# A change to a kernel

A Trainium2 kernel in raw Bass. Each change is traced through the code before it is run; then its result is given, and at the end why.

## The inputs

From the reference program:

~~~python
D_MODEL = 2048
BATCH = 1
SEQ = 512
DEPTH = 1
DEC_BATCH = 8
DEC_SEQ = 8
PAST_LEN = 2048
PAGE_SIZE = 128
MIX_WIDTH = D_MODEL
ATTN_WIDTH = MIX_WIDTH // 2
CONV_DIM = MIX_WIDTH - ATTN_WIDTH
HEAD_DIM = 64
N_HEADS = ATTN_WIDTH // HEAD_DIM
KV_HEADS = 4
Q_PER_KV = N_HEADS // KV_HEADS
KV_WIDTH = KV_HEADS * HEAD_DIM
N_BRANCH = 3
BLOCK = 64
N_SEL = 16
WINDOW = 512
CONV_W = 3
D_FF = 4 * D_MODEL
ALPHA = (2.0 * DEPTH) ** 0.25
BETA = (8.0 * DEPTH) ** -0.25
LN_EPS = 1e-5
Q_BLOCK = 32
NEG = -1e30
FORCED_SCORE = 1e9
PROJ_SPLITS = (ATTN_WIDTH, 2 * KV_WIDTH, 2 * KV_WIDTH, 2 * KV_WIDTH, N_HEADS * N_BRANCH, CONV_DIM, CONV_DIM, CONV_DIM)
PROJ_WIDTH = sum(PROJ_SPLITS)
kernel_name = 'nsa_shortconv_hymba_deepnorm_step'
_drawn_inputs = setup_inputs
def setup_inputs(seed: int = 0) -> dict:
    key = jax.random.key(seed)
    ks = jax.random.split(key, 20)
    nrm = jax.random.normal
    f32 = jnp.float32
    n_pages = PAST_LEN // PAGE_SIZE
    n_pool = (DEC_BATCH * n_pages * 5) // 4
    win_buf = min(WINDOW, PAST_LEN)
    page_table = jax.random.permutation(ks[6], n_pool)[:DEC_BATCH * n_pages].reshape(DEC_BATCH, n_pages).astype(jnp.int32)
    return {
        'x_prompt': nrm(ks[0], (BATCH, SEQ, D_MODEL), f32),
        'x_sample': nrm(ks[1], (DEC_BATCH, DEC_SEQ, D_MODEL), f32),
        'cache_cmp': nrm(ks[2], (DEPTH, n_pool, PAGE_SIZE, 2, KV_HEADS, HEAD_DIM), f32),
        'cache_slc': nrm(ks[3], (DEPTH, n_pool, PAGE_SIZE, 2, KV_HEADS, HEAD_DIM), f32),
        'cache_win': nrm(ks[4], (DEPTH, DEC_BATCH, win_buf, 2, KV_HEADS, HEAD_DIM), f32),
        'state_conv': nrm(ks[5], (DEPTH, DEC_BATCH, CONV_W - 1, CONV_DIM), f32),
        'page_table': page_table,
        'w_in': nrm(ks[7], (DEPTH, D_MODEL, PROJ_WIDTH), f32) * D_MODEL ** -0.5,
        'w_cmp_k': (1.0 + 0.1 * nrm(ks[8], (DEPTH, BLOCK, HEAD_DIM), f32)) / BLOCK,
        'w_cmp_v': (1.0 + 0.1 * nrm(ks[9], (DEPTH, BLOCK, HEAD_DIM), f32)) / BLOCK,
        'conv_w': nrm(ks[10], (DEPTH, CONV_W, CONV_DIM), f32) * CONV_W ** -0.5,
        'w_out': nrm(ks[11], (DEPTH, MIX_WIDTH, D_MODEL), f32) * (MIX_WIDTH ** -0.5 * BETA),
        'ln1_g': 1.0 + 0.02 * nrm(ks[12], (DEPTH, D_MODEL), f32),
        'ln1_b': 0.02 * nrm(ks[13], (DEPTH, D_MODEL), f32),
        'w_mlp1': nrm(ks[14], (DEPTH, D_MODEL, D_FF), f32) * D_MODEL ** -0.5,
        'w_mlp2': nrm(ks[15], (DEPTH, D_FF, D_MODEL), f32) * (D_FF ** -0.5 * BETA),
        'ln2_g': 1.0 + 0.02 * nrm(ks[16], (DEPTH, D_MODEL), f32),
        'ln2_b': 0.02 * nrm(ks[17], (DEPTH, D_MODEL), f32),
    }
def setup_inputs(seed=0):
    import zlib
    import numpy as np
    out = dict(_drawn_inputs(seed))
    spreads = {}
    factors = {'cache_cmp': 6.808,
     'cache_slc': 5.639,
     'w_cmp_k': 8.0,
     'w_cmp_v': 8.0,
     'ln1_g': 2.784,
     'ln1_b': 2.677,
     'ln2_g': 2.906,
     'ln2_b': 2.826}
    for name, (base, spread) in spreads.items():
        noise = np.random.default_rng([zlib.crc32(name.encode()), seed]).standard_normal(out[name].shape)
        drawn = base * np.exp(spread * noise) if base else spread * noise
        out[name] = jnp.asarray(drawn.astype(out[name].dtype))
    for name, factor in factors.items():
        out[name] = (out[name] * factor).astype(out[name].dtype)
    return out
~~~

## The kernel

This version passes the check below. Parts that the changes do not touch are left out, as marked.

~~~python
from contextlib import ExitStack
import numpy as np
import concourse.bass as bass
from concourse import mybir
ALU = mybir.AluOpType
ACT = mybir.ActivationFunctionType
AX = mybir.AxisListType
F32 = mybir.dt.float32
F32R = mybir.dt.float32r
I32 = mybir.dt.int32
U32 = mybir.dt.uint32
P = 128
D = 2048
TP = 512
NB, TS = 8, 8
TN = NB * TS
T = TP + TN
# ... lines 18 to 21 left out
PAST = PAGE * NPAGE
WIN = 512
HD = 64
G, R = 4, 4
BLK = 64
NBLK = PAST // BLK
PBLK = TP // BLK
# ... lines 29 to 33 left out
NEG = -1e30
SCALE = HD ** -0.5
ALPHA = 2.0 ** 0.25
KT = D // P
PT_TOK = TP // P
C_Q, C_KV, C_G, C_XIN = 0, 1024, 2560, 2608
C_BG, C_CG = C_XIN + CONV, C_XIN + 2 * CONV
NG = 3 * G * R
NKV = 12
KV_CMP, KV_SLC, KV_WIN = 0, 4, 8
# ... lines 44 to 46 left out
S_Q = S_CONV + 3 * NCONV
S_KV = S_Q + 8
S_OUT = S_KV + NKV
# ... lines 50 to 68 left out
        self.eng, self.sem, self.n, self.loop = eng, sem, 0, 0
# ... lines 70 to 73 left out
    def wait(self):
        self.eng.wait_ge(self.sem, self.loop + self.n)
# ... lines 76 to 86 left out
def build(nc, x_prompt, x_sample, cache_cmp, cache_slc, cache_win, state_conv, page_table, w_in, w_cmp_k,
# ... lines 88 to 91 left out
    with ctx:
        def sem(name):
            return ctx.enter_context(nc.semaphore(name))
        base = -(-nc.sbuf_base // 64) * 64
        W0 = base
        A0 = W0 + 6 * 8192
        B0 = A0 + 2 * KT * T * 4
        C0 = B0 + (8 + NKV) * T * 4
        K0 = C0 + KT * T * 4
        fixed = [K0]
        def at(name, offset, shape, dt=F32):
            return nc.alloc_sbuf_tensor_at(name, shape, dt, offset=offset)
# ... lines 104 to 118 left out
        q_t = at("q_t", B0, [P, R, 2, T])
        kv_t = at("kv_t", B0 + 8 * T * 4, [P, NKV, T])
        mix = at("mix", C0, [P, KT, T])
        xin = at("xin", C0, [P, T])
# ... lines 123 to 135 stand in the diff
        grp_of = at("grp_of", W0 + 47136, [P, G])
        pair_of = at("pair_of", W0 + 47168, [P, 2 * R * 2])
        before = at("before", W0 + 47232, [P, TS])
        gn = at("gn", W0 + 47264, [P, PT_TOK, NG])
        gs = at("gs", W0 + 48032, [P, 3, NB])
# ... lines 141 to 144 left out
        X0 = W0 + 52288
        tri = at("tri", C0 + 4736, [P, P // TS, TS])
        gexp = at("gexp", C0 + 5248, [NG, 3, P])
# ... lines 148 to 171 stand in the diff
        pq = [at(f"pq{i}", X0 + 24576 + 2048 * i, [P, TP]) for i in range(2)]
        pst = [at(f"pst{i}", X0 + 28672 + 64 * i, [P, 3, 2]) for i in range(4)]
        NS_COLS = PAST + TS + WIN + TS
# ... lines 175 to 200 left out
        ident = const("ident", [P, P])
# ... lines 202 to 218 left out
        ps = ctx.enter_context(nc.psum_tensor("ps", [P, 8, 512], F32))
        def banks(a, n, cols):
            return ps[:, a:a + n, 0:cols]
        def flat(a, cols, rows=P):
            return ps[0:rows, a:a + 2, :].rearrange("p b c -> p (b c)")[:, 0:cols]
# ... lines 224 to 228 left out
        s_par = sem("s_par")
        s_x = [sem(f"s_x{t}") for t in range(PT_TOK + 1)]
        s_asked, s_wcmp, s_pt, s_idx = sem("s_asked"), sem("s_wcmp"), sem("s_pt"), sem("s_idx")
        s_const = sem("s_const")
        s_w = [sem(f"s_w{i}") for i in range(2)]
        s_hi, s_lo, s_gemm, s_acc = sem("s_hi"), sem("s_lo"), sem("s_gemm"), sem("s_acc")
        s_tr = sem("s_tr")
        s_pre = sem("s_pre")
        s_xhi, s_xlo, s_xsave, s_small = sem("s_xhi"), sem("s_xlo"), sem("s_xsave"), sem("s_small")
        s_gath = [sem(f"s_gath{i}") for i in range(2)]
        s_idx1, s_gfree, s_part, s_sel, s_cmpv = sem("s_idx1"), sem("s_gfree"), sem("s_part"), sem("s_sel"), sem("s_cmpv")
        s_gate = sem("s_gate")
# ... lines 241 to 246 stand in the diff
        s_sg = [sem(f"s_sg{i}") for i in range(4)]
        s_wb, s_vn = [sem(f"s_wb{i}") for i in range(2)], [sem(f"s_vn{i}") for i in range(2)]
        t_i, t_qb, t_kt, t_ke, t_qk, t_se, t_mx, t_ex, t_sc, t_pt, t_pe, t_pv, t_of = (sem(n) for n in
            ("t_i", "t_qb", "t_kt", "t_ke", "t_qk", "t_se", "t_mx", "t_ex", "t_sc", "t_pt", "t_pe", "t_pv", "t_of"))
        t_oc, t_ot = sem("t_oc"), sem("t_ot")
        s_mhi, s_mlo = sem("s_mhi"), sem("s_mlo")
        s_xr = [sem(f"s_xr{i}") for i in range(XR)]
        l_mean, l_sub, l_sq, l_acc, l_eps, l_sd, l_mul, l_aff, l_lo = (sem(n) for n in
            ("l_mean", "l_sub", "l_sq", "l_acc", "l_eps", "l_sd", "l_mul", "l_aff", "l_lo"))
        l_sum, l_rep, s_pick = sem("l_sum"), sem("l_rep"), sem("s_pick")
        f_rl, f_f, f_h, f_l = sem("f_rl"), sem("f_f"), sem("f_h"), sem("f_l")
        o_tr, o_cp = sem("o_tr"), [sem(f"o_cp{i}") for i in range(2)]
        s_dve, s_pool = sem("s_dve"), sem("s_pool")
        s_zlT, s_zlv, s_zout, s_out = sem("s_zlT"), sem("s_zlv"), sem("s_zout"), sem("s_out")
        block = ctx.enter_context(nc.Block())
        def times_cmp(v, m):
            rows = gath[v][:, :, m * G * HD:(m + 1) * G * HD].rearrange("p j (g d) -> p j g d", g=G)
# ... lines 264 to 391 left out
        def _(pool):
            pc = Chain(pool, s_pool)
# ... lines 394 to 423 left out
            def cmp_gather(i, v):
# ... lines 425 to 428 left out
                pool.sem_inc(s_asked, 1)
# ... lines 430 to 432 left out
            with pool.Fori(0, NGATH // 2) as i:
                for v in range(2):
                    cmp_gather(i, v)
# ... lines 436 to 442 stand in the diff
                                       base=0, pattern=[[-TS, P // TS], [0, TS]], channel_multiplier=1))
            for br in range(3):
                pc(nc.gpsimd.affine_select(out=gexp[:, br, :].rearrange("c (h t) -> c h t", t=TS),
# ... lines 446 to 450 left out
            pc.wait()
            pc(nc.gpsimd.affine_select(out=tri[:, :, :], in_=tri[:, :, :], compare_op=ALU.is_ge, fill=0.0,
                                       base=-1, pattern=[[TS, P // TS], [1, TS]], channel_multiplier=-1))
# ... lines 454 to 462 stand in the diff
            pc(nc.gpsimd.affine_select(out=causal[:, :], in_=causal[:, :], compare_op=ALU.is_ge, fill=NEG,
                                       base=TP - P, pattern=[[-1, 2 * TP - P]], channel_multiplier=1))
            pc.wait()
            pool.sem_inc(s_mask, 1)
            def seq_q(h, i):
                pool.wait_ge(t_qk, 6 * h + 6 + 12 * i)
                nc.gpsimd.tensor_copy(sq_[h][:, :, :], qbd[:, bass.ds(2 * i + h, 1), :, :].rearrange("p b a n -> p (b a) n")).then_inc(t_qb, 1)
            def seq_gather(h, i):
                for hh in range(2):
                    pool.wait_ge(t_pv, 6 * h + 2 * hh + 2 + 12 * i)
                    nc.gpsimd.tensor_copy(idx1[2 * h + hh][:, :], idx[:, bass.ds(4 * i + 2 * h + hh, 1)]).then_inc(t_i, 1)
                    pool.wait_ge(t_i, 2 * h + hh + 1 + 4 * i)
                    pool.sem_inc(s_asked, 1)
# ... lines 476 to 482 stand in the diff
            seq_q(0, 0)
            seq_q(1, 0)
# ... lines 485 to 489 left out
        def split_hi(act, s, pairs=0):
            act.wait_ge(s_w[s % 2], raw_in(s, pairs))
            act.wait_ge(s_gemm, s + 1 + 2 * pairs)
            nc.scalar.activation(w_hi[s % 2][:, :], w_raw[s % 2][:, :], ACT.Copy).then_inc(s_hi, 1)
        def split_lo(dve, s, pairs=0):
            dve.wait_ge(s_hi, s + 1 + 2 * pairs)
            nc.vector.tensor_tensor(w_lo[s % 2][:, :], w_raw[s % 2][:, :], w_hi[s % 2][:, :].bitcast(F32),
                                    ALU.subtract).then_inc(s_lo, 1)
        def acc(s):
            return banks(2 * (s % 2), 2, TH)
        def y_copy(eng, n):
            q, t = n // (PT_TOK + 1), n % (PT_TOK + 1)
            rows = P if t < PT_TOK else TN
# ... lines 503 to 509 left out
        def _(act):
# ... lines 511 to 516 left out
            for m in range(4):
                act.dma_start(w_rows[:, m * HD:(m + 1) * HD], (w_cmp_k, w_cmp_v)[m // 2][0]).then_inc(s_wr, 16)
            def x_high(t):
                n = P if t < PT_TOK else TN
                for q in range(4):
                    act.wait_ge(s_tr, 4 * t + q + 1)
                    src = ps[:, 4 * (t % 2) + q, :].rearrange("p (k c) -> p k c", c=P)[:, :, 0:n]
                    nc.scalar.activation(x_hi[:, 4 * q:4 * q + 4, t * P:t * P + n], src, ACT.Copy).then_inc(s_xhi, 1)
            for t in range(PT_TOK + 1):
                if t == PT_TOK - 1:
                    split_hi(act, S_GATE)
                x_high(t)
# ... lines 529 to 556 stand in the diff
                for br in range(2):
                    last = nc.scalar.activation(pS[u % 4][:, br, 0:n], pS[u % 4][:, br, 0:n], ACT.Exp,
                                                bias=st[:, 0, br:br + 1], scale=-1.0, accum_out=st[:, 1, br:br + 1])
                last.then_inc(s_ex, 1)
            def p_q(a, r):
                nc.scalar.activation(pq[a][:, :], q_t[:, bass.ds(r, 1), a, 0:TP].rearrange("p r t -> p (r t)"), ACT.Copy, scale=SCALE).then_inc(s_q, 1)
            def p_act(r, last):
                for u in range(16):
# ... lines 565 to 567 left out
                    nc.scalar.activation(pT[u % 3][:, 0:2 * nk, :].rearrange("p x q -> p (x q)"), flat(4, 2 * nk * P), ACT.Copy).then_inc(s_pe, 1)
                    if u + 2 < 16 or not last:
                        p_exp(u + 2, r)
                    if u in (7, 13) and not last:
# ... lines 572 to 578 stand in the diff
            p_exp(1, 0)
            with act.Fori(0, R - 1) as r:
                p_act(r, False)
            p_act(R - 1, True)
            def k_copy(h, i, c):
# ... lines 584 to 586 left out
                nc.scalar.activation(kT[kp][:, :, :], banks(2 * kp, 2, 512), ACT.Copy).then_inc(t_ke, 1)
# ... lines 588 to 593 left out
            def p_copy(h, i, g):
                act.wait_ge(t_pt, 12 + 6 * h + g + 1 + 12 * i)
                act.wait_ge(t_pv, 6 * h + g + 7 + 12 * i)
                bank = 5 + 2 * (g % 2)
# ... lines 598 to 681 left out
        def _(dve):
# ... lines 683 to 750 left out
            def conv_y(s, it, c):
# ... lines 752 to 761 left out
                dve.sem_inc(s_acc, 1)
            def compress(i, v):
# ... lines 764 to 772 left out
                fold_rows(v % 2, 1, part[v % 2][:, :].unsqueeze(1)).then_inc(s_part, 1)
                dve.wait_ge(s_part, v + 1 + 4 * i)
# ... lines 775 to 782 stand in the diff
                for u in range(6):
                    s, c = S_CONV + u, 2 * i + u // 3
# ... lines 785 to 797 left out
            def keep(dst, s, it):
                done(s, it)
                nc.vector.tensor_copy(dst.rearrange("p (h t) -> p h t", h=2), acc(s)).then_inc(s_acc, 1)
# ... lines 801 to 805 left out
            nc.vector.tensor_copy(zl_rows[:, :], flat(4, CONV, 2 + 2 * NB)).then_inc(s_zlv, 1)
            def keep_pair(i):
                for u in range(2):
                    keep(kv_t[:, bass.ds(2 * i + u, 1), :].rearrange("p r t -> p (r t)"), S_KV + u, 2 * i)
                    split_lo(dve, S_KV + u + 2, i)
            for m in range(2):
                keep_pair(m)
                dve.wait_ge(s_acc, 2 + S_KV + 2 * m + 2)
                rows = kv_t[:, KV_CMP + 2 * m:KV_CMP + 2 * m + 2, 0:TP].rearrange("p a (n l) -> p a n l", l=BLK)
                dc(nc.vector.tensor_tensor(tmp[:, :, :, :], rows, wt[:, m, :].unsqueeze(1).unsqueeze(1).broadcast_to([P, 2, PBLK, BLK]), ALU.mult))
# ... lines 816 to 916 stand in the diff
                dc.wait()
            each(lambda b, row: nc.vector.max(m8[:, b, :], row))
# ... lines 919 to 922 left out
            each(lambda b, row: nc.vector.match_replace(row, m5[:, b, :], row, -2.0))
            dc(nc.vector.tensor_scalar(mb[:, :, :], vals[:, :, 0:NBLK], -1.5, NEG, ALU.is_gt, ALU.mult))
# ... lines 925 to 938 stand in the diff
                st, n = pst[u % 4], (UNIT_TILE[u % 8] + 1) * P
                dve.wait_ge(s_qk, u + 2 + 16 * r)
# ... lines 941 to 990 left out
            def k_part_max(h, i, c):
                dve.wait_ge(t_se, 1 + 6 * h + c + 1 + 12 * i)
                parts = (((PAST, TS, 4), (PAST + TS + WIN, TS, 6)) if c == 5 else ((PAST + TS, WIN, 5),) if c == 4 else ((c * 512, 512, c),))
# ... lines 994 to 1013 left out
            def s_out_add(h, i):
                dve.wait_ge(t_ot, h + 1 + 2 * i)
                for gl in range(2):
                    half = slice(gl * HD, (gl + 1) * HD)
# ... lines 1018 to 1156 left out
        def _(pe):
# ... lines 1158 to 1182 left out
            def gemm(s, it, acts, kts=KT, tiles=1, n=P, ready=None, before=0):
                pe.wait_ge(s_lo, s + 1 + it)
                pe.wait_ge(s_acc, s + 1 + it)
                hi, lo = w_hi[s % 2], w_lo[s % 2]
                a_hi, a_lo = acts
                for j in range(tiles):
                    out = banks(2 * (s % 2) + 4 * j, 2, TH)
                    for k in range(kts):
                        if ready is not None and j == 0:
                            pe.wait_ge(ready, before + k + 1)
                        at_ = (k * tiles + j) * n
                        for m, (w, x) in enumerate(((hi, a_hi), (hi, a_lo), (lo, a_hi))):
                            for h in range(2):
                                last = nc.tensor.matmul(out[:, h, :], w[:, at_:at_ + n], x[:, k, h * TH:(h + 1) * TH],
                                                        start=(k == 0 and m == 0), stop=(k == kts - 1 and m == 2))
                last.then_inc(s_gemm, 1)
            pe.wait_ge(s_xlo, XU)
            x_parts = (x_hi, x_lo)
# ... lines 1201 to 1215 left out
            with pe.Fori(0, R) as i:
                for u in range(2):
                    gemm(S_Q + u, 2 * i, x_parts)
            pe.wait_ge(s_cmpv, 2 + NB)
# ... lines 1220 to 1231 stand in the diff
                for m in range(NKV):
# ... lines 1233 to 1288 stand in the diff
                if j % 4 == 0:
                    pe.wait_ge(s_q, j // 4 + 1 + 2 * r)
                pe.wait_ge(s_mx, 2 * j + 2 + 16 * r)
                for br, kv in enumerate((KV_SLC, KV_WIN)):
                    for gl in range(2):
                        half = slice(gl * HD, (gl + 1) * HD)
# ... lines 1295 to 1305 left out
            def p_pv(j, r):
# ... lines 1307 to 1311 left out
                for x in range(2 * nk):
                    br, kt = x // nk, x % nk
                    for gl in range(2):
                        v0 = ((KV_SLC, KV_WIN)[br] + 2 + a) * P + gl * HD
                        last = nc.tensor.matmul(ps[gl * HD:(gl + 1) * HD, 6 + a, i * P:(i + 1) * P], kvn[:, kt, v0:v0 + HD],
# ... lines 1317 to 1323 stand in the diff
            pe.sem_inc(s_pt_, 4)
            pe.sem_inc(s_pv, 2)
            def p_pe(r, last):
# ... lines 1327 to 1350 left out
            def k_qk(h, i, c):
# ... lines 1352 to 1356 left out
                for m in range(1 if c < 5 else 2):
                    for a in range(2):
                        rows = slice(a * HD, (a + 1) * HD)
# ... lines 1360 to 1365 left out
            def s_turn(h, i, g):
                pe.wait_ge(t_sc, 6 * h + g + 1 + 12 * i)
                pe.wait_ge(t_pe, 6 * h + g + 1 + 12 * i)
                bank = 5 + 2 * (g % 2)
# ... lines 1370 to 1495 left out
~~~

## The check

Each version is built for the chip and then run in the instruction-level simulator with its race detector on. The run must end, and the outputs must be finite and agree with the reference within bounds. A version can fail by a data race, a semaphore race, a deadlock, NaN or inf, wrong values, a read of memory that it has not written, or a refusal by the build. The simulator fills memory that was never written with NaN and refuses most reads of bytes that still belong to an earlier tile. The race detector takes semaphore waits and drains, with what follows from them, as order. Queue order serves between TensorE's matmuls and transposes, except in the row-tile case below; on another engine it does not order a compute instruction's write after an earlier compute instruction's read, whatever the distance. It also counts as data races, when nothing orders them, two engines on one PSUM bank and 32-partition quadrant, reads included; two matmuls from different row tiles of one tiling mode into one bank and quadrant; and two Pool instructions in which different Q7 cores both read or both write the same 16 partitions, the cores being counted from each operand's start partition. A wait on an engine's compute instruction covers its earlier compute instructions. Most reads of SBUF or PSUM bytes last written under another tensor's name are refused, padding included.

## Change 1, to the kernel above

~~~diff
--- before.py
+++ after.py
@@ -123,13 +123,12 @@
         ZW = 2 + TP + NB * (2 + TS)
         zpad = at("zpad", C0 + 2304, [P, ZW])
         fir = at("fir", C0 + 4736, [P, ZW])
-        cmp_t0 = at("cmp_t0", C0 + 7168, [P, NB, 4, NBLK])
+        cmp_t0 = at("cmp_t0", C0 + 7168, [P, 4, NB, NBLK])
         gates0 = at("gates0", C0 + 11264, [P, T])
         st_in = at("st_in", B0 + 40960, [2 * NB, CONV])
         zl_rows = at("zl_rows", C0, [2 + 2 * NB, CONV])
         kvn = at("kvn", W0, [P, PT_TOK + 1, NKV * P])
         qbd = at("qbd", W0 + 30720, [P, NB, 2, P])
-        cmp_t = at("cmp_t", W0 + 38912, [P, NB, 4, NBLK])
         causal = at("causal", W0 + 43008, [P, 2 * TP - P])
         same = at("same", W0 + 46592, [P, P])
         tok_of = at("tok_of", W0 + 47104, [P, TS])
@@ -148,24 +147,27 @@
         gtmp = at("gtmp", X0 + 2048, [P, 3, TN])
         tmp = at("tmp", C0 + 13568, [P, 2, PBLK, BLK])
         kc = at("kc", C0 + 7040, [P, 4, PBLK])
-        kbd = at("kbd", C0 + 6784, [P, 2, 2 * PBLK])
+        kst = at("kst", C0 + 4096, [P, 2, 32])
+        st1 = at("st1", C0 + 4352, [P, PT_TOK * 16])
+        scT = at("scT", C0 + 13568, [P, TP])
+        sc = at("sc", C0 + 15616, [P, PT_TOK, P])
+        gn0 = at("gn0", C0 + 17664, [P, PT_TOK, NG])
         e8 = at("e8", X0 + 11520, [PBLK, P])
         vcn = at("vcn", X0 + 12032, [PBLK, G * HD])
-        vbd = at("vbd", X0 + 14080, [P, 2 * R, P])
-        sc = at("sc", X0 + 18176, [P, PT_TOK, P])
+        vbd = at("vbd", X0 + 14080, [P, 2, P])
+        in_pair = at("in_pair", X0 + 15104, [P, 4])
+        ssT = at("ssT", X0 + 18176, [P, 2 * P])
         cbias = at("cbias", C0 + 6912, [P, PT_TOK, PBLK])
-        st1 = at("st1", X0 + 20352, [P, PT_TOK * 16])
-        st2 = at("st2", X0 + 20608, [P, PT_TOK * 16])
         pct = at("pct", X0 + 20864, [P, TP])
         ss = at("ss", X0 + 22912, [P, NB, NBLK])
         pg = at("pg", X0 + 23936, [P, NB, NBLK])
         vals = at("vals", X0 + 24960, [P, NB, 40])
         st3 = at("st3", X0 + 26304, [P, NB])
         st4 = at("st4", X0 + 26336, [P, NB])
-        m8 = at("m8", X0 + 38656, [P, NB, 8])
-        m5 = at("m5", X0 + 38912, [P, NB, 8])
-        pcts = at("pcts", X0 + 26368, [NBLK, NB, P])
-        vcs = at("vcs", X0 + 30464, [NBLK, NB, 2, P])
+        m8 = at("m8", X0 + 27648, [P, NB, 8])
+        m5 = at("m5", X0 + 27904, [P, NB, 8])
+        pcts = at("pcts", X0 + 26368, [P, 2, P])
+        vcs = at("vcs", X0 + 30464, [P, 2, 2, P])
         pS = [at(f"pS{i}", X0 + 4096 * i, [P, 2, TP]) for i in range(4)]
         pT = [at(f"pT{i}", X0 + (16384, 20480, 65536)[i], [P, 8, P]) for i in range(3)]
         assert X0 + 65536 + 4096 <= B0
@@ -241,6 +243,7 @@
         s_wr = sem("s_wr")
         s_kvT, s_kvn, s_kvout = sem("s_kvT"), sem("s_kvn"), sem("s_kvout")
         s_one, s_b, s_a = sem("s_one"), sem("s_b"), sem("s_a")
+        s_kst, s_ct, s_cv, s_ca, s_qz = sem("s_kst"), sem("s_ct"), sem("s_cv"), sem("s_ca"), sem("s_qz")
         s_mask = sem("s_mask")
         s_q, s_qk, s_mx, s_ex, s_sc, s_pt_, s_pe, s_pv, s_of = (sem(n) for n in
             ("s_q", "s_qk", "s_mx", "s_ex", "s_sc", "s_ptr", "s_pe", "s_pv", "s_of"))
@@ -436,7 +439,7 @@
             pool.wait_ge(s_acc, 2 + S_Q)
             pc(nc.gpsimd.memset(tri[:, :, :], 1.0))
             pc(nc.gpsimd.memset(gexp[:, :, :], 0.0))
-            pc(nc.gpsimd.memset(kbd[:, :, :], 0.0))
+            pc(nc.gpsimd.memset(kst[:, :, :], 0.0))
             pc(nc.gpsimd.memset(cbias[:, :, :], 0.0))
             pc.wait()
             pc(nc.gpsimd.affine_select(out=tri[:, :, :], in_=tri[:, :, :], compare_op=ALU.is_ge, fill=0.0,
@@ -454,9 +457,8 @@
             pc.wait()
             pool.sem_inc(s_mask, 1)
             pool.wait_ge(s_gemm, 2 + S_OUT)
-            pool.wait_ge(s_cmpv, 2 + NB)
-            pc(nc.gpsimd.tensor_copy(cmp_t[:, :, :, :].rearrange("p b m n -> p (b m n)"),
-                                     cmp_t0[:, :, :, :].rearrange("p b m n -> p (b m n)")))
+            nc.gpsimd.memset(qbd[:, :, :, :], 0.0).then_inc(s_qz, 1)
+            pool.wait_ge(s_qz, 1)
             pc(nc.gpsimd.memset(wmask[:, :], 0.0))
             pc(nc.gpsimd.memset(causal[:, :], 0.0))
             pc.wait()
@@ -476,7 +478,6 @@
                     nc.gpsimd.indirect_dma_start(
                         sg[2 * h + hh][:, :, :].rearrange("p j c -> p (j c)"), None, slc_rows,
                         bass.IndirectOffsetOnAxis(ap=idx1[2 * h + hh][:, 0:1], axis=0)).then_inc(s_sg[2 * h + hh], 16)
-            pool.wait_ge(s_b, 10)
             seq_gather(0, 0)
             pool.wait_ge(s_pv, 2 + UNITS)
             pool.wait_ge(s_of, 2 + 2 * R)
@@ -529,28 +530,40 @@
             split_hi(act, S_CONV)
             act.wait_ge(s_gate, 1)
             nc.scalar.activation(gates0[0:NG, :], gates0[0:NG, :], ACT.Sigmoid).then_inc(s_gate, 1)
-            with act.Fori(0, (S_OUT - 2) // 2) as i:
+            with act.Fori(0, (S_KV + 5) // 2) as i:
                 for u in range(2):
                     split_hi(act, 2 + u, i)
-            split_hi(act, S_OUT - 1)
+            split_hi(act, S_KV + 7)
+            act.wait_ge(s_ct, 1)
+            nc.scalar.activation(scT[:, :], ps[:, 6, :], ACT.Copy).then_inc(s_ca, 1)
+            split_hi(act, S_KV + 8)
+            split_hi(act, S_KV + 9)
+            act.wait_ge(s_cv, 2)
+            nc.scalar.activation(sc[:, :, :], sc[:, :, :], ACT.Exp, scale=SCALE).then_inc(s_ca, 1)
+            split_hi(act, S_KV + 10)
+            split_hi(act, S_KV + 11)
+            act.wait_ge(s_ct, 3)
+            act.wait_ge(s_gemm, 2 + S_OUT)
+            nc.scalar.activation(pct[:, :], ps[:, 7, :], ACT.Copy).then_inc(s_a, 1)
             for t in range(PT_TOK + 1):
                 n = P if t < PT_TOK else TN
                 act.wait_ge(s_kvT, t + 1)
                 nc.scalar.activation(kvn[0:n, t, :].rearrange("p (b c) -> p b c", b=3), ps[0:n, 3 * (t % 2):3 * (t % 2) + 3, :], ACT.Copy).then_inc(s_kvn, 1)
-            act.wait_ge(s_b, 3)
-            nc.scalar.activation(sc[:, :, :], sc[:, :, :], ACT.Exp, scale=SCALE).then_inc(s_a, 1)
-            act.wait_ge(s_b, 4)
+            act.wait_ge(s_one, 5)
+            nc.scalar.activation(vcs[:, :, :, :].rearrange("p c a n -> p (c a n)"), ps[:, 5, :], ACT.Copy).then_inc(s_a, 1)
+            act.wait_ge(s_b, 5)
             nc.scalar.activation(ss[:, :, :], ss[:, :, :], ACT.Exp).then_inc(s_a, 1)
-            act.wait_ge(s_one, 7)
-            nc.scalar.activation(pct[:, :], ps[:, 0, :], ACT.Copy).then_inc(s_a, 1)
+            act.wait_ge(s_zout, 32)
+            def cmp_out(r, a, bank):
+                nc.scalar.activation(mix[:, 2 * r + a, 0:TP], ps[:, bank, :], ACT.Copy).then_inc(s_a, 1)
+            act.wait_ge(s_one, 6)
+            for r in range(R):
+                cmp_out(r, 0, r)
             act.wait_ge(s_one, 9)
-            nc.scalar.activation(pcts[:, :, :].rearrange("p b n -> p (b n)"), flat(5, NB * P, NBLK), ACT.Copy).then_inc(s_a, 1)
+            nc.scalar.activation(pcts[:, :, :].rearrange("p c n -> p (c n)"), ps[:, 6, 2 * P:4 * P], ACT.Copy).then_inc(s_a, 1)
             act.wait_ge(s_one, 10)
-            nc.scalar.activation(vcs[:, :, :, :].rearrange("p (c b) a n -> p c (b a n)", c=4), ps[0:NBLK, 0:4, :], ACT.Copy).then_inc(s_a, 1)
-            act.wait_ge(s_zout, 32)
-            for j in range(2 * R):
-                act.wait_ge(s_one, 11 + j)
-                nc.scalar.activation(mix[:, j, 0:TP], ps[:, j % 4, :], ACT.Copy).then_inc(s_a, 1)
+            for r in range(R):
+                cmp_out(r, 1, (4, 0, 1, 7)[r])
             def p_exp(u, r):
                 act.wait_ge(s_mx, u + 3 + 16 * r)
                 st, n = pst[u % 4], (UNIT_TILE[u % 8] + 1) * P
@@ -572,7 +585,7 @@
                         act.wait_ge(s_qk, 1 + (8 if u == 7 else 16) + 16 * r)
                         p_q(u // 13, r + 1)
             act.sem_inc(s_pe, 1)
-            act.wait_ge(s_b, 10)
+            act.wait_ge(s_b, 8)
             p_q(0, 0)
             p_q(1, 0)
             p_exp(0, 0)
@@ -775,8 +788,8 @@
                 dve.sem_inc(s_gfree, 1)
             def keep_cmp(i, h):
                 dve.wait_ge(s_sel, 2 + 2 * h + 2 + 4 * i)
-                nc.vector.tensor_copy(cmp_t0[:, bass.ds(2 * i + h, 1), :, :].rearrange("p b m n -> p (b m n)"),
-                                      ps[:, 4 + h, 0:4 * NBLK]).then_inc(s_cmpv, 1)
+                nc.vector.tensor_copy(cmp_t0[:, :, bass.ds(2 * i + h, 1), :].rearrange("p m b n -> p (b m) n"),
+                                      ps[:, 4 + h, 0:4 * NBLK].rearrange("p (m n) -> p m n", m=4)).then_inc(s_cmpv, 1)
             dve.wait_ge(s_wcmp, 32)
             split_lo(dve, S_CONV + 1)
             for i in dc.turns(NCONV // 2, 42):
@@ -816,101 +829,107 @@
                 dc.wait()
                 dc(nc.vector.tensor_reduce(kc[:, 2 * m:2 * m + 2, :], tmp[:, :, :, :], AX.X, ALU.add))
                 dc.wait()
-            with dve.Fori(2, NKV // 2 - 1) as i:
-                keep_pair(i)
-            keep(kv_t[:, NKV - 2, :], S_KV + NKV - 2, 0)
-            keep(kv_t[:, NKV - 1, :], S_KV + NKV - 1, 0)
-            dc(nc.vector.memset(qbd[:, :, :, :], 0.0))
             dve.wait_ge(s_mask, 1)
+            for a in range(2):
+                for gl in range(2):
+                    half = slice(gl * HD, (gl + 1) * HD)
+                    last = nc.vector.tensor_copy(kst[half, a, a * 16 + gl * PBLK:a * 16 + (gl + 1) * PBLK], kc[half, a, :])
+            last.then_inc(s_kst, 1)
+            keep_pair(2)
+            dve.wait_ge(s_ct, 1)
+            nc.vector.tensor_copy(gn0[:, :, :].rearrange("p t c -> p (t c)"), ps[:, 7, 0:PT_TOK * NG]).then_inc(s_cv, 1)
+            keep_pair(3)
+            heads = sc[:, :, :].rearrange("p i (x n) -> p (i x) n", n=PBLK)
+            dve.wait_ge(s_ct, 2)
+            dc(nc.vector.tensor_tensor(sc[:, :, :].rearrange("p i (x n) -> p i x n", n=PBLK),
+                                       ps[:, 7, :].rearrange("p (i x n) -> p i x n", i=PT_TOK, n=PBLK),
+                                       cbias[:, :, :].unsqueeze(2).broadcast_to([P, PT_TOK, 16, PBLK]), ALU.add))
+            dc.wait()
+            dc(nc.vector.tensor_reduce(st1[:, :], heads, AX.X, ALU.max))
+            dc.wait()
+            dc(nc.vector.tensor_scalar(st1[:, :], st1[:, :], NEG / 10, None, ALU.max))
+            dc.wait()
+            nc.vector.tensor_tensor(heads, heads, st1[:, :].unsqueeze(2).broadcast_to([P, PT_TOK * 16, PBLK]), ALU.subtract).then_inc(s_cv, 1)
+            keep(kv_t[:, 8, :], S_KV + 8, 0)
+            split_lo(dve, S_KV + 10)
+            dve.wait_ge(s_ca, 2)
+            dc(nc.vector.tensor_reduce(st1[:, :], heads, AX.X, ALU.add))
+            dc.wait()
+            dc(nc.vector.tensor_scalar(st1[:, :], st1[:, :], 1e-30, None, ALU.max))
+            dc.wait()
+            dc(nc.vector.reciprocal(st1[:, :], st1[:, :]))
+            dc.wait()
+            dve.wait_ge(s_cv, 1)
+            for i in range(PT_TOK):
+                parts = st1[:, i * 16:(i + 1) * 16].rearrange("p (r a g) -> p r a g", r=R, a=2)
+                dc(nc.vector.tensor_tensor(parts, parts, gn0[:, i, :].rearrange("p (a g r m) -> p m r a g", a=2, g=2, r=R)[:, 0], ALU.mult))
+            dc.wait()
+            nc.vector.tensor_tensor(heads, heads, st1[:, :].unsqueeze(2).broadcast_to([P, PT_TOK * 16, PBLK]), ALU.mult).then_inc(s_cv, 1)
+            keep(kv_t[:, 9, :], S_KV + 9, 0)
+            split_lo(dve, S_KV + 11)
+            keep(kv_t[:, 10, :], S_KV + 10, 0)
+            keep(kv_t[:, 11, :], S_KV + 11, 0)
+            dve.wait_ge(s_qz, 1)
+            for gl in range(2):
+                half = slice(gl * HD, (gl + 1) * HD)
+                for a in range(2):
+                    g = 2 * a + gl
+                    last = nc.vector.tensor_scalar(qbd[half, :, a, g * 32:(g + 1) * 32].rearrange("p b (r t) -> p b r t", r=R),
+                                                   q_t[half, :, a, TP:T].rearrange("p r (b t) -> p b r t", b=NB), SCALE, None, ALU.mult)
+            last.then_inc(s_b, 1)
             dc(nc.vector.tensor_reduce(tok_of[:, :], ident[:, :].rearrange("p (x t) -> p t x", t=TS), AX.X, ALU.add))
             dc(nc.vector.tensor_reduce(grp_of[:, :], ident[:, :].rearrange("p (g x) -> p g x", g=G), AX.X, ALU.add))
             dc(nc.vector.tensor_reduce(pair_of[:, :], ident[:, :].rearrange("p (j n) -> p j n", n=PBLK), AX.X, ALU.add))
-            dc(nc.vector.tensor_reduce(before[:, :], tri[:, :, :].rearrange("p x t -> p t x"), AX.X, ALU.add))
             dc(nc.vector.tensor_copy(e8[:, :].rearrange("n (x m) -> n x m", m=PBLK),
                                      ident[0:PBLK, 0:PBLK].unsqueeze(1).broadcast_to([PBLK, P // PBLK, PBLK])))
             dc.wait()
+            dve.wait_ge(s_one, 1)
+            dc(nc.vector.tensor_tensor(gtmp[:, :, :].rearrange("p m (b t) -> p (m b) t", t=TS),
+                                       ps[:, 7, 0:3 * TN].rearrange("p (x t) -> p x t", t=TS),
+                                       tok_of[:, :].unsqueeze(1).broadcast_to([P, 3 * NB, TS]), ALU.mult))
+            nc.vector.tensor_copy(vcn[:, :], ps[0:PBLK, 6, 0:G * HD]).then_inc(s_b, 1)
+            dc.wait()
+            dc(nc.vector.tensor_reduce(gs[:, :, :].rearrange("p m b -> p (m b)"),
+                                       gtmp[:, :, :].rearrange("p m (b t) -> p (m b) t", t=TS), AX.X, ALU.add))
+            dc(nc.vector.tensor_reduce(in_pair[:, :], pair_of[:, :].rearrange("p (r x) -> p x r", r=R), AX.X, ALU.add))
+            dve.wait_ge(s_one, 2)
+            nc.vector.tensor_copy(ssT[:, :], ps[:, 6, 2 * P:4 * P]).then_inc(s_b, 1)
+            dc(nc.vector.tensor_reduce(before[:, :], tri[:, :, :].rearrange("p x t -> p t x"), AX.X, ALU.add))
+            dc(nc.vector.tensor_copy(gn[:, :, :].rearrange("p t c -> p (t c)"), gn0[:, :, :].rearrange("p t c -> p (t c)")))
+            dc.wait()
+            dve.wait_ge(s_one, 3)
+            dve.wait_ge(s_b, 3)
+            nc.vector.tensor_tensor(vbd[:, :, :].rearrange("p a (g d) -> p (a g) d", g=2),
+                                    ps[:, 7, 0:G * HD].rearrange("p (x d) -> p x d", d=HD),
+                                    in_pair[:, :].unsqueeze(2).broadcast_to([P, G, HD]), ALU.mult).then_inc(s_b, 1)
+            dve.wait_ge(s_one, 4)
+            seqs = ps[:, 6, 0:NB * NBLK].rearrange("p (b n) -> p b n", b=NB)
+            dc(nc.vector.tensor_reduce(st3[:, :], seqs, AX.X, ALU.max))
+            dc.wait()
+            nc.vector.tensor_tensor(ss[:, :, :], seqs, st3[:, :].unsqueeze(2).broadcast_to([P, NB, NBLK]), ALU.subtract).then_inc(s_b, 1)
             for g in range(G):
                 dc(nc.vector.tensor_scalar(same[:, g * 32:(g + 1) * 32].rearrange("p (r t) -> p r t", r=R),
                                            tok_of[:, :].unsqueeze(1).broadcast_to([P, R, TS]), grp_of[:, g:g + 1], None, ALU.mult))
+            dc(nc.vector.memset(vals[:, :, :], -1.0))
+            dve.wait_ge(s_a, 3)
+            dc(nc.vector.tensor_reduce(st4[:, :], ss[:, :, :], AX.X, ALU.add))
+            dc.wait()
+            dc(nc.vector.reciprocal(st4[:, :], st4[:, :]))
+            dc.wait()
+            nc.vector.tensor_tensor(ss[:, :, :], ss[:, :, :], st4[:, :].unsqueeze(2).broadcast_to([P, NB, NBLK]), ALU.mult).then_inc(s_b, 1)
+            dve.wait_ge(s_b, 6)
+            nc.vector.tensor_tensor(pg[:, :, :], ss[:, :, :], gs[:, 0, :].unsqueeze(2).broadcast_to([P, NB, NBLK]), ALU.mult).then_inc(s_b, 1)
             for m in range(2):
                 dc(nc.vector.tensor_scalar(nmask[:, m, :], before[:, :], NEG, None, ALU.mult))
-            for gl in range(2):
-                half = slice(gl * HD, (gl + 1) * HD)
-                dc(nc.vector.tensor_copy(kbd[half, :, gl * PBLK:(gl + 1) * PBLK], kc[half, 0:2, :]))
-                for a in range(2):
-                    g = 2 * a + gl
-                    dc(nc.vector.tensor_scalar(qbd[half, :, a, g * 32:(g + 1) * 32].rearrange("p b (r t) -> p b r t", r=R),
-                                               q_t[half, :, a, TP:T].rearrange("p r (b t) -> p b r t", b=NB), SCALE, None, ALU.mult))
             for m, kv in enumerate((KV_SLC, KV_WIN)):
                 dc(nc.vector.tensor_copy(kn[:, m, :, :], kv_t[:, kv:kv + 2, TP:T]))
-            dc.wait()
-            dve.sem_inc(s_b, 1)
-            dve.wait_ge(s_one, 1)
-            dc(nc.vector.tensor_copy(gn[:, :, :].rearrange("p t c -> p (t c)"), ps[:, 6, 0:PT_TOK * NG]))
-            dve.wait_ge(s_one, 2)
-            dc(nc.vector.tensor_tensor(gtmp[:, :, :].rearrange("p m (b t) -> p (m b) t", t=TS),
-                                       ps[:, 7, 0:3 * TN].rearrange("p (x t) -> p x t", t=TS),
-                                       tok_of[:, :].unsqueeze(1).broadcast_to([P, 3 * NB, TS]), ALU.mult))
-            dc.wait()
-            dc(nc.vector.tensor_reduce(gs[:, :, :].rearrange("p m b -> p (m b)"),
-                                       gtmp[:, :, :].rearrange("p m (b t) -> p (m b) t", t=TS), AX.X, ALU.add))
             dve.wait_ge(s_mask, 2)
             dc(nc.vector.tensor_scalar(wmask[:, :].rearrange("p (j c) -> p j c", j=4)[:, :, 0:2],
                                        before[:, :].rearrange("p (q j) -> p j q", j=4), -NEG, NEG, ALU.mult, ALU.add))
-            dve.wait_ge(s_one, 3)
-            nc.vector.tensor_copy(vcn[:, :], ps[0:PBLK, 0, 0:G * HD]).then_inc(s_b, 1)
-            dve.wait_ge(s_one, 4)
-            dc(nc.vector.tensor_tensor(sc[:, :, :].rearrange("p i (x n) -> p i x n", n=PBLK),
-                                       ps[:, 1, :].rearrange("p (i x n) -> p i x n", i=PT_TOK, n=PBLK),
-                                       cbias[:, :, :].unsqueeze(2).broadcast_to([P, PT_TOK, 16, PBLK]), ALU.add))
-            dc.wait()
-            heads = sc[:, :, :].rearrange("p i (x n) -> p (i x) n", n=PBLK)
-            dc(nc.vector.tensor_reduce(st1[:, :], heads, AX.X, ALU.max))
-            dc.wait()
-            dc(nc.vector.tensor_scalar(st1[:, :], st1[:, :], NEG / 10, None, ALU.max))
-            dc.wait()
-            dve.wait_ge(s_b, 2)
-            nc.vector.tensor_tensor(heads, heads, st1[:, :].unsqueeze(2).broadcast_to([P, PT_TOK * 16, PBLK]), ALU.subtract).then_inc(s_b, 1)
-            dve.wait_ge(s_one, 5)
-            seqs = ps[:, 2, 0:NB * NBLK].rearrange("p (b n) -> p b n", b=NB)
-            dc(nc.vector.tensor_reduce(st3[:, :], seqs, AX.X, ALU.max))
-            dc.wait()
-            dve.wait_ge(s_b, 3)
-            nc.vector.tensor_tensor(ss[:, :, :], seqs, st3[:, :].unsqueeze(2).broadcast_to([P, NB, NBLK]), ALU.subtract).then_inc(s_b, 1)
-            dve.wait_ge(s_one, 6)
-            for a in range(2):
-                last = nc.vector.tensor_tensor(
-                    vbd[:, a:2 * R:2, :].rearrange("p r (g d) -> p r g d", g=2),
-                    ps[:, 3, a * P:(a + 1) * P].rearrange("p (g d) -> p g d", g=2).unsqueeze(1).broadcast_to([P, R, 2, HD]),
-                    pair_of[:, :].rearrange("p (r a g) -> p a r g", a=2, g=2)[:, a].unsqueeze(3).broadcast_to([P, R, 2, HD]), ALU.mult)
-            last.then_inc(s_b, 1)
-            dve.wait_ge(s_a, 1)
-            dc(nc.vector.tensor_reduce(st2[:, :], heads, AX.X, ALU.add))
-            dc.wait()
-            dc(nc.vector.tensor_scalar(st2[:, :], st2[:, :], 1e-30, None, ALU.max))
-            dc.wait()
-            dc(nc.vector.reciprocal(st2[:, :], st2[:, :]))
-            dc.wait()
-            for i in range(PT_TOK):
-                dc(nc.vector.tensor_tensor(st1[:, i * 16:(i + 1) * 16].rearrange("p (r a g) -> p r a g", r=R, a=2),
-                                           st2[:, i * 16:(i + 1) * 16].rearrange("p (r a g) -> p r a g", r=R, a=2),
-                                           gn[:, i, :].rearrange("p (a g r m) -> p m r a g", a=2, g=2, r=R)[:, 0], ALU.mult))
-            dc.wait()
-            nc.vector.tensor_tensor(heads, heads, st1[:, :].unsqueeze(2).broadcast_to([P, PT_TOK * 16, PBLK]), ALU.mult).then_inc(s_b, 1)
-            dve.wait_ge(s_a, 2)
-            dc(nc.vector.tensor_reduce(st4[:, :], ss[:, :, :], AX.X, ALU.add))
-            dc.wait()
-            dc(nc.vector.reciprocal(st4[:, :], st4[:, :]))
-            dc.wait()
-            nc.vector.tensor_tensor(ss[:, :, :], ss[:, :, :], st4[:, :].unsqueeze(2).broadcast_to([P, NB, NBLK]), ALU.mult).then_inc(s_b, 1)
-            dve.wait_ge(s_b, 7)
-            nc.vector.tensor_tensor(pg[:, :, :], ss[:, :, :], gs[:, 0, :].unsqueeze(2).broadcast_to([P, NB, NBLK]), ALU.mult).then_inc(s_b, 1)
-            dc(nc.vector.memset(vals[:, :, :], -1.0))
             dve.wait_ge(s_one, 8)
             dc.wait()
-            dc(nc.vector.tensor_copy(vals[:, :, 1:NBLK - 1], ps[:, 4, 0:NB * NBLK].rearrange("p (b n) -> p b n", b=NB)[:, :, 1:NBLK - 1]))
-            dc.wait()
-            dve.sem_inc(s_b, 1)
+            dc(nc.vector.tensor_copy(vals[:, :, 1:NBLK - 1], ps[:, 6, 0:NB * NBLK].rearrange("p (b n) -> p b n", b=NB)[:, :, 1:NBLK - 1]))
+            dc.wait()
             def each(op):
                 for b in range(NB):
                     dc(op(b, vals[:, b, :]))
@@ -925,14 +944,16 @@
             dc.wait()
             dc(nc.vector.memset(mb[:, :, 0:1], 0.0))
             dc(nc.vector.memset(mb[:, :, NBLK - 1:NBLK], 0.0))
-            dve.wait_ge(s_one, 19)
-            outs = flat(4, NB * P).rearrange("p (b a g x) -> p b a g x", b=NB, a=2, g=2)
+            dve.wait_ge(s_one, 11)
             for gl in range(2):
+                half = slice(gl * HD, (gl + 1) * HD)
                 for a in range(2):
-                    half = slice(gl * HD, (gl + 1) * HD)
-                    dc(nc.vector.tensor_copy(mix[half, a:2 * R:2, TP:T].rearrange("p r (b t) -> p b r t", b=NB),
-                                             outs[half, :, a, gl, :].rearrange("p b (r t) -> p b r t", r=R)))
-            dve.wait_ge(s_a, 5 + 2 * R)
+                    for c in range(2):
+                        x = (2 * c + a) * HD + gl * 32
+                        dc(nc.vector.tensor_copy(
+                            mix[half, a:2 * R:2, TP + c * 4 * TS:TP + (c + 1) * 4 * TS].rearrange("p r (j t) -> p j r t", j=4),
+                            ps[half, 2:6, x:x + 32].rearrange("p j (r t) -> p j r t", r=R)))
+            dve.wait_ge(s_a, 12)
             dc.wait()
             dve.sem_inc(s_b, 1)
             def p_scores(u, r):
@@ -1220,12 +1241,35 @@
             for c in range(NCONV):
                 last = nc.tensor.transpose(flat(4, CONV, 2 + 2 * NB)[:, c * P:(c + 1) * P], zlast[:, c, :], ident[:, :])
             last.then_inc(s_zlT, 1)
-            with pe.Fori(0, NKV // 2) as i:
-                for u in range(2):
-                    gemm(S_KV + u, 2 * i, x_parts)
+            for u in range(6):
+                gemm(S_KV + u, 0, x_parts)
+            pe.wait_ge(s_kst, 1)
+            for a in range(2):
+                for r in range(R):
+                    nc.tensor.matmul(ps[32 * r:32 * r + 32, 6, :], kst[:, a, :], q_t[:, r, a, 0:TP], start=(a == 0), stop=(a == 1),
+                                     tile_position=(0, 32 * r))
+            pe.wait_ge(s_gate, 2)
+            for t in range(PT_TOK):
+                last = nc.tensor.transpose(ps[:, 7, t * NG:(t + 1) * NG], gates0[0:NG, t * P:(t + 1) * P], ident[0:NG, 0:NG])
+            last.then_inc(s_ct, 1)
+            for u in range(6, 8):
+                gemm(S_KV + u, 0, x_parts)
+            pe.wait_ge(s_ca, 1)
+            pe.wait_ge(s_cv, 1)
+            for t in range(PT_TOK):
+                last = nc.tensor.transpose(ps[:, 7, t * P:(t + 1) * P], scT[:, t * P:(t + 1) * P], ident[:, :])
+            last.then_inc(s_ct, 1)
+            for u in range(8, 10):
+                gemm(S_KV + u, 0, x_parts)
+            pe.wait_ge(s_cv, 3)
+            for t in range(PT_TOK):
+                last = nc.tensor.transpose(ps[:, 7, t * P:(t + 1) * P], sc[:, t, :], ident[:, :])
+            last.then_inc(s_ct, 1)
+            for u in range(10, 12):
+                gemm(S_KV + u, 0, x_parts)
             pe.wait_ge(s_acc, 2 + S_OUT)
             pe.wait_ge(s_zlv, 1)
-            for t in range(PT_TOK + 1):
+            def kv_turn(t):
                 n = P if t < PT_TOK else TN
                 if t >= 2:
                     pe.wait_ge(s_kvn, t - 1)
@@ -1233,56 +1277,62 @@
                     last = nc.tensor.transpose(ps[0:n, 3 * (t % 2) + m // 4, (m % 4) * P:(m % 4 + 1) * P],
                                                kv_t[:, m, t * P:t * P + n], ident[:, :])
                 last.then_inc(s_kvT, 1)
-            pe.wait_ge(s_gate, 2)
-            for t in range(PT_TOK):
-                last = nc.tensor.transpose(ps[:, 6, t * NG:(t + 1) * NG], gates0[0:NG, t * P:(t + 1) * P], ident[0:NG, 0:NG])
+            kv_turn(0)
+            pe.wait_ge(s_a, 1)
+            for m in range(3):
+                nc.tensor.matmul(ps[:, 7, m * TN:(m + 1) * TN], gexp[:, m, :], gates0[0:NG, TP:T], start=True, stop=True)
+            for a in range(2):
+                last = nc.tensor.transpose(ps[0:PBLK, 6, a * P:(a + 1) * P], kc[:, 2 + a, :], ident[:, :])
             last.then_inc(s_one, 1)
-            pe.wait_ge(s_mask, 1)
-            for m in range(3):
-                last = nc.tensor.matmul(ps[:, 7, m * TN:(m + 1) * TN], gexp[:, m, :], gates0[0:NG, TP:T], start=True, stop=True)
+            kv_turn(1)
+            pe.wait_ge(s_b, 2)
+            for c in range(2):
+                for a in range(2):
+                    for j in range(4):
+                        last = nc.tensor.matmul(ps[32 * j:32 * j + 32, 6, (2 + c) * P:(3 + c) * P], cmp_t0[:, a, 4 * c + j, :],
+                                                qbd[:, 4 * c + j, a, :], start=(a == 0), stop=(a == 1), tile_position=(0, 32 * j))
             last.then_inc(s_one, 1)
-            pe.wait_ge(s_b, 1)
+            kv_turn(2)
+            pe.wait_ge(s_b, 2)
+            nc.tensor.matmul(ps[:, 7, 0:G * HD], e8[:, :], vcn[:, :], start=True, stop=True).then_inc(s_one, 1)
+            kv_turn(3)
+            pe.wait_ge(s_b, 3)
+            for c in range(2):
+                last = nc.tensor.transpose(ps[:, 6, c * P:(c + 1) * P], ssT[:, c * P:(c + 1) * P], ident[:, :])
+            last.then_inc(s_one, 1)
+            kv_turn(4)
+            pe.wait_ge(s_kvn, PT_TOK)
+            for c in range(2):
+                for a in range(2):
+                    x = 2 * c + a
+                    last = nc.tensor.transpose(ps[:, 5, x * P:(x + 1) * P], cmp_t0[:, 2 + a, 4 * c:4 * c + 4, :].rearrange("p b n -> p (b n)"), ident[:, :])
+            last.then_inc(s_one, 1)
+            pe.wait_ge(s_b, 4)
             pe.wait_ge(s_kvn, PT_TOK + 1)
-            for a in range(2):
-                last = nc.tensor.transpose(ps[0:PBLK, 0, a * P:(a + 1) * P], kc[:, 2 + a, :], ident[:, :])
+            def cmp_pv(r, a, bank):
+                rows = slice(32 * r, 32 * r + 32)
+                return nc.tensor.matmul(ps[:, bank, :], vbd[rows, a, :], pct[rows, :], start=True, stop=True)
+            for r in range(R):
+                last = cmp_pv(r, 0, r)
             last.then_inc(s_one, 1)
-            for i in range(PT_TOK):
-                for r in range(R):
-                    for a in range(2):
-                        o = i * P + (2 * r + a) * 16
-                        last = nc.tensor.matmul(ps[:, 1, o:o + 16], q_t[:, r, a, i * P:(i + 1) * P], kbd[:, a, :], start=True, stop=True)
+            cmp_pv(0, 1, 4).then_inc(s_one, 1)
+            pe.wait_ge(s_b, 6)
+            nc.tensor.matmul(ps[:, 6, 0:NB * NBLK], same[:, :], ss[:, :, :].rearrange("p b n -> p (b n)"), start=True, stop=True).then_inc(s_one, 1)
+            pe.wait_ge(s_b, 7)
+            for c in range(2):
+                last = nc.tensor.transpose(ps[:, 6, (2 + c) * P:(3 + c) * P], pg[:, 4 * c:4 * c + 4, :].rearrange("p b n -> p (b n)"), ident[:, :])
             last.then_inc(s_one, 1)
-            pe.wait_ge(s_mask, 2)
-            for b in range(NB):
+            pe.wait_ge(s_a, 5)
+            for r in range(1, R):
+                last = cmp_pv(r, 1, (4, 0, 1, 7)[r])
+            last.then_inc(s_one, 1)
+            pe.wait_ge(s_a, 9)
+            for c in range(2):
                 for a in range(2):
-                    last = nc.tensor.matmul(ps[:, 2, b * NBLK:(b + 1) * NBLK], qbd[:, b, a, :], cmp_t[:, b, a, :], start=(a == 0), stop=(a == 1))
-            last.then_inc(s_one, 1)
-            pe.wait_ge(s_b, 2)
-            nc.tensor.matmul(ps[:, 3, 0:G * HD], e8[:, :], vcn[:, :], start=True, stop=True).then_inc(s_one, 1)
-            pe.wait_ge(s_b, 6)
-            for i in range(PT_TOK):
-                last = nc.tensor.transpose(ps[:, 0, i * P:(i + 1) * P], sc[:, i, :], ident[:, :])
-            last.then_inc(s_one, 1)
-            pe.wait_ge(s_b, 7)
-            nc.tensor.matmul(ps[:, 4, 0:NB * NBLK], same[:, :], ss[:, :, :].rearrange("p b n -> p (b n)"), start=True, stop=True).then_inc(s_one, 1)
-            pe.wait_ge(s_b, 8)
-            for b in range(NB):
-                last = nc.tensor.transpose(flat(5, NB * P, NBLK)[:, b * P:(b + 1) * P], pg[:, b, :], ident[:, :])
-            last.then_inc(s_one, 1)
-            pe.wait_ge(s_a, 3)
-            for b in range(NB):
-                for a in range(2):
-                    m = 2 * b + a
-                    last = nc.tensor.transpose(ps[0:NBLK, m // 4, (m % 4) * P:(m % 4 + 1) * P], cmp_t[:, b, 2 + a, :], ident[:, :])
-            last.then_inc(s_one, 1)
-            for j in range(2 * R):
-                pe.wait_ge(s_a, 5 + max(0, j - 3))
-                nc.tensor.matmul(ps[:, j % 4, :], vbd[:, j, :], pct[:, :], start=True, stop=True).then_inc(s_one, 1)
-            pe.wait_ge(s_b, 9)
-            for b in range(NB):
-                for a in range(2):
-                    o = (2 * b + a) * HD
-                    last = nc.tensor.matmul(flat(4, NB * P)[:, o:o + HD], vcs[:, b, a, :], pcts[:, b, a * HD:(a + 1) * HD], start=True, stop=True)
+                    for j in range(4):
+                        rows = slice(32 * j, 32 * j + 32)
+                        last = nc.tensor.matmul(ps[:, 2 + j, (2 * c + a) * HD:(2 * c + a + 1) * HD], vcs[rows, c, a, :],
+                                                pcts[rows, c, a * HD:(a + 1) * HD], start=True, stop=True)
             last.then_inc(s_one, 1)
             def p_qk(j, r):
                 a, n = j // 4 % 2, (UNIT_TILE[2 * j % 8] + 1) * P
@@ -1317,7 +1367,7 @@
                                                 pT[(2 * j + gl) % 3][:, x, :], start=(x == 0), stop=(x == 2 * nk - 1))
                         if x == 2 * nk - 1:
                             last.then_inc(s_pv, 1)
-            pe.wait_ge(s_b, 10)
+            pe.wait_ge(s_b, 8)
             for first in (t_qk, t_pv, t_pt):
                 pe.sem_inc(first, 12)
             pe.sem_inc(s_qk, 1)
~~~

### Trace

1. Hunks in order.
- `cmp_t0` becomes `[P,4,NB,NBLK]`; `cmp_t` is removed.
- New tensors `kst`, `st1`, `scT`, `sc`, `gn0` in C0 and `in_pair`, `ssT` in X0; `vbd`, `pcts`, `vcs`, `m8`, `m5` are resized or moved.
- New semaphores `s_kst`, `s_ct`, `s_cv`, `s_ca`, `s_qz`.
- Pool: memset of `kst` for `kbd`; `qbd` memset with `s_qz`; the `s_cmpv` wait and `wait_ge(s_b, 10)` go.
- ACT: `split_hi` tail unrolled; reads of banks 6, 7, 5; `cmp_out` from banks 0-3, then 4, 0, 1, 7; `s_b` 10 becomes 8.
- DVE: `keep_cmp` layout; prompt softmax moved into the KV gemms; new `s_b` numbering; final copy from banks 2-5.
- PE: gemms unrolled; column-tiled matmuls into bank 6; row-tiled `cmp_pv` and final matmuls; `s_b` 8.

2. C0 bytes. `scT` 13568-15616 and `sc` 15616-17664 alias `tmp` (4096 bytes, 13568-17664). `gn0` is 17664-18432. `kst` 4096-4352 and `st1` 4352-4608 lie in old `zpad`, below `tri` at 4736. Is `scT` written while `tmp` is live? The last `tmp` reduce has `dc.wait()`, then the copies raising `s_kst`, PE's wait, `s_ct` 1, ACT's write: ordered. `kst` is zeroed after `pool.wait_ge(s_acc, 2 + S_Q)`, and DVE's `wait_ge(s_mask, 1)` stands before its copies. `mix` overwrites C0: chunk j spans 2304j onward, `cmp_t0` (7168-11264) lies in chunks 3-4, `gates0` in 4-5. ACT's first `mix` write waits `s_one` 6, after every PE read of them (`s_ct` 1, `s_one` 1, 2, 5). The `gn0` copy is closed by `dc.wait()` before `s_b` 4, which PE waits for before `s_one` 6.

3. ACT count. `S_OUT - 2 = S_KV + 10` gave `(S_KV+10)//2` trips and then `S_OUT - 1 = S_KV+11`, so coverage 2..S_KV+10 needs S_KV odd. NCONV = 8 follows from 4 turns of 2; with S_KV odd the new loop has (S_KV+5)/2 trips and covers 2..S_KV+6, then 7 to 11 follow. No slab is skipped. `S_CONV` is left out.

4. Deadlock among the gemms. `s_kst` follows `keep_pair(1)`, which splits slabs up to 5; PE runs gemms 0-5, the score matmuls, `s_ct` 1. `keep_pair(2)` splits 6 and 7; `split_hi(7)` stands before ACT's `s_ct` wait and needs only gemm 5. Gemms 6, 7 run. PE waits `s_ca` 1, `s_cv` 1, both given after `s_ct` 1. `keep_pair(3)` needs `split_hi` 8, 9, which follow the `scT` copy. `s_ct` 2 gives `s_cv` 2, Exp gives `s_ca` 2, but `split_lo(S_KV+10)` stands before DVE's `s_ca` wait: ACT does Exp, then `split_hi(10)`, which needs gemm 8, already issued before PE's `s_cv` 3 wait. No cycle forms.

5. Banks 6 and 7 during the gemms, which use 0-3. Bank 6 is written by tiles (0, 32r), one quadrant each, `start` at a=0: independent quadrants, per the Trainium skill's "PSUM — Partial Sum Buffer". ACT reads 6, DVE reads 7 after `s_ct` 1. Bank 7 is rewritten after `s_cv` 1, again after `s_cv` 3, read by ACT after `s_ct` 3, rewritten after `s_a` 1. `pct` (X0+20864) waits for all gemms. Each step has its wait.

6. `s_b` values: 1 `qbd`, 2 `vcn`, 3 `ssT`, 4 `vbd`, 5 `ss` subtract, 6 `ss` scale, 7 `pg`, 8 final. `s_one`: 1 gates and `kc`, 2 sequence scores, 3 `e8`, 4 `ssT` transposes, 5 bank 5, 6 `cmp_pv` a=0, 7 bank 4, 8 `same`, 9 `pg`, 10, 11. `s_a`: 1 `pct`, 2 `vcs`, 3 Exp, 4-7, 8 `pcts`, 9-12. The final waits 8, 11, 12 match.

7. Bank 7 and 6 after the gemms. The `e8` matmul waits `s_b` 2, the `vcn` copy issued after the `gtmp` read of bank 7; a wait on an engine's compute instruction covers its earlier compute instructions. Bank 6: PE writes after `s_b` 2, DVE reads (`s_b` 3), PE writes after `s_b` 3, DVE reads up to `s_b` 5, PE writes after `s_b` 6. The sequence scores open c=0 (start, accumulate) and finish before c=1 starts, so the cleared bits harm nothing.

8. Bank 6 at `s_one` 8 and 9. PE issues the `same` matmul (`s_one` 8), waits `s_b` 7, then transposes `pg` into `ps[:, 6, (2 + c) * P:(3 + c) * P]` (`s_one` 9). DVE, after `pg` (`s_b` 7), runs `dve.wait_ge(s_one, 8)` and then copies `vals` from `ps[:, 6, 0:NB * NBLK]`. What orders that read with the transposes? PE's last wait, `s_b` 7, is raised before the read. DVE waits only for `s_one` 8, not 9. Both touch bank 6 on all 128 partitions, columns 0-255 against 256-511. The same skill page says disjoint columns of one bank and quadrant still collide. In the passing code the read was from bank 4, the transposes went to banks 5-6, and `dve.sem_inc(s_b, 1)` after the copy fed `pe.wait_ge(s_b, 9)`; that increment is removed. No line closes this pair: TensorE write against VectorE read, unordered.

9. The same read against ACT. ACT waits `s_one` 9 and copies `pcts` from `ps[:, 6, 2 * P:4 * P]`. Its waits are `s_b` 5, `s_zout`, `s_one` 6 and 9; through PE they reach only `s_b` 7. DVE's read does not wait on `s_a` 8 either. Two engines read bank 6 unordered, a second conflict.

10. Row tiles. `cmp_pv(r, 0, r)` uses four row tiles into banks 0-3, distinct. `cmp_pv(0, 1, 4)` goes to bank 4. Later r=1 writes bank 0, r=2 bank 1 after `s_a` 5, which covers ACT's copies of banks 0 and 1 (`s_a` 4, 5). Bank 7 was last read for `s_b` 4. The final matmuls put row tile j in bank 2+j after `s_a` 9, which covers banks 2, 3 (`s_a` 6, 7), bank 4 (`s_a` 9), bank 5 (`s_a` 2) and `pcts`. These close. How the builder takes `tile_position`, and operands starting at partition 96 without one, is decided in lines that are not printed; the skill's "TensorE: Matmul & The Clock Gate" lists 0/32/64/96 as legal starts.

11. Removed Pool wait. `seq_gather(0, 0)` still waits `t_pv >= 2`, seeded by PE after `pe.wait_ge(s_b, 8)`, so the gathers stay behind the block. The `qbd` memset follows `s_gemm >= 2 + S_OUT`, and DVE waits `s_qz` 1 before filling it. `pcts` (26368-27392), `m8` (27648) and `vals` (24960-26240) are disjoint.

12. Weighing. Counts agree and no cycle was found. The bank-6 pair of step 8 has no ordering wait on any schedule, and step 9 repeats it with ACT. A build refusal of the tiled matmuls would come earlier but no printed line shows one. The forecast is a failure by a PSUM bank conflict on bank 6, between the `pg` transposes and the `vals` copy, reported as a data race.

Verdict before the run: it fails with a data race (chance of passing: 7 in 100).

### Result

The version failed with a data race.

~~~text
PsumBankConflict: PSUM bank conflict (core 0): DVE READ(ps) and the earlier PE WRITE(ps) both use PSUM bank 6, partitions 0-31, and nothing orders them: the earlier instruction is PE instruction #4600 and engine DVE is only synchronized with PE instructions through #4598.
Prior Instruction I-7047 :  PE Matmult out=[dt.float32@ps_set+3456:[[4096, 128], [1, 128]]] in=[dt.float32@ident_173_set:[[128, 128], [1, 128]], dt.float32@pg_106_set+128:[[256, 128], [1, 128]]] start_tensor_calc=True stop_tensor_calc=True is_transpose=True tile_size=(128, 128) tile_position=(0, 0)  update:S[s_one]++1
Current Instruction I-2755 : DVE TensorCopy wait:S[s_dve]>=206 out=[dt.float32@vals_107_set+1:[[320, 128], [40, 8], [1, 30]]] in=[dt.float32@ps_set+3073:[[4096, 128], [32, 8], [1, 30]]]  update:S[s_dve]++1
~~~

## Trying a fix

Step 8 found this fault. The message's PE write is the `pg` transpose, PE #4600, at `ps_set+3456`, bank 6 column 384; the DVE read is the `vals` copy at +3073. DVE is synchronized through #4598, so `s_one` 8 leaves the transposes unordered.

~~~diff
--- before.py
+++ after.py
@@ -919,4 +919,6 @@
             nc.vector.tensor_tensor(ss[:, :, :], ss[:, :, :], st4[:, :].unsqueeze(2).broadcast_to([P, NB, NBLK]), ALU.mult).then_inc(s_b, 1)
             dve.wait_ge(s_b, 6)
+            dve.wait_ge(s_one, 8)
+            dc(nc.vector.tensor_copy(vals[:, :, 1:NBLK - 1], ps[:, 6, 0:NB * NBLK].rearrange("p (b n) -> p b n", b=NB)[:, :, 1:NBLK - 1]))
             nc.vector.tensor_tensor(pg[:, :, :], ss[:, :, :], gs[:, 0, :].unsqueeze(2).broadcast_to([P, NB, NBLK]), ALU.mult).then_inc(s_b, 1)
             for m in range(2):
@@ -927,7 +929,4 @@
             dc(nc.vector.tensor_scalar(wmask[:, :].rearrange("p (j c) -> p j c", j=4)[:, :, 0:2],
                                        before[:, :].rearrange("p (q j) -> p j q", j=4), -NEG, NEG, ALU.mult, ALU.add))
-            dve.wait_ge(s_one, 8)
-            dc.wait()
-            dc(nc.vector.tensor_copy(vals[:, :, 1:NBLK - 1], ps[:, 6, 0:NB * NBLK].rearrange("p (b n) -> p b n", b=NB)[:, :, 1:NBLK - 1]))
             dc.wait()
             def each(op):
~~~

The `vals` copy now precedes the `pg` multiply, whose `s_b` 7 the transposes await; ACT's `pcts` read at `s_one` 9 follows them. No count changes. The `same` matmul needs only `s_b` 6, so no cycle forms, and earlier `dc.wait()` calls cover the `vals` memset. What remains is a fault in the later row-tiled matmuls or the final `mix` copies, which the first failure may have hidden. Chance of passing: 80 in 100.

The patched version passed the check.

The run confirms that the moved `vals` copy closes both conflicts on bank 6; the patched version was not run on a chip. The patch cures the fault and keeps the whole change. It gives up the overlap of the `pg` multiply with the `same` matmul. Another place to mend is an increment after the original `vals` copy, awaited by PE before the transposes, with the later `s_b` counts raised. The hunks were tested together only.

## Why change 1 failed

The deciding rule is in the Trainium skill's "PSUM — Partial Sum Buffer": accesses of two engines must be ordered per bank and quadrant, even on disjoint columns.

Before the change the `vals` copy read bank 4, while the `pg` transposes went to banks 5 and 6, so those two shared no bank; the increment after the copy, awaited as `s_b` 9, ordered the read before the final matmuls into bank 4.

On a chip, an overlap in time raises `PSUM_COLLISION` and can corrupt the read, per that page; not run.

The trace in hindsight. Step 8 decided it and named the reported pair. Step 1 is false in "New tensors `kst`, `st1`, `scT`, `sc`, `gn0`": `st1` and `sc` already existed in X0 and were moved to C0. Step 3 rested on left-out lines: "4 turns" is not printed, and the parity of `S_KV` was inferred. Step 9's conflict is not in the message; it follows from the code, and the patch orders it too, since the `vals` copy now precedes `s_b` 7 and with it `s_one` 9. The result settles step 10's doubt, since the build accepted the tiled matmuls. The patched version, which moves the `vals` copy with its `s_one` wait and drops one `dc.wait()`, supports steps 4 to 7, 10 and 11 in the simulator.

To carry over. When a change packs two PSUM results into different columns of one bank, list every engine's access to that bank and check that each pair on different engines that shares a 32-partition quadrant is ordered by semaphore waits, directly or through other engines. A wait on the reader's own producer does not cover the TensorE writes issued after it.
